# A change to a kernel

A Trainium2 kernel in Tile for eight cores. Each change is traced through the code before it is run; then its result is given, and at the end why.

## The inputs

From the reference program:

~~~python
D_MODEL = 2048
BATCH = 1
SEQ = 256
DEPTH = 1
MIX_W = D_MODEL
DN_HEADS = 8
DN_HEAD_DIM = MIX_W // (2 * DN_HEADS)
DN_W = DN_HEADS * DN_HEAD_DIM
SB_HEADS = 8
SB_HEAD_DIM = MIX_W // (2 * SB_HEADS)
SB_W = SB_HEADS * SB_HEAD_DIM
CONV_K = 4
DN_CHUNK = 64
SB_BLOCK = 128
D_FF = ((8 * D_MODEL // 3 + 255) // 256) * 256
PLE_DIM = 256
RMS_EPS = 1e-6
L2_EPS = 1e-6
IN_SIZES = (DN_W, DN_W, DN_W, DN_W, DN_HEADS, DN_HEADS, SB_W, SB_W, SB_W)
IN_COLS = sum(IN_SIZES)
IN_SPLITS = tuple(int(s) for s in np.cumsum(IN_SIZES)[:-1])
kernel_name = "hybrid_deltanet_stickbreaking_macaron_block"
_drawn_inputs = setup_float32
def setup_float32(seed: int = 0) -> dict:
    key = jax.random.key(0)
    ks = jax.random.split(key, 24)
    f32 = jnp.float32
    nrm = lambda k, shape, fan_in: jax.random.normal(k, shape, f32) * (fan_in ** -0.5)
    gain = lambda k, shape: 1.0 + 0.02 * jax.random.normal(k, shape, f32)
    dt = jnp.exp(jax.random.uniform(ks[20], (DEPTH, DN_HEADS), f32, np.log(1e-3), np.log(1e-1)))
    return {
        "x": jax.random.normal(ks[0], (BATCH, SEQ, D_MODEL), f32),
        "p": jax.random.normal(ks[1], (DEPTH, BATCH, SEQ, PLE_DIM), f32),
        "ffn1_norm": gain(ks[2], (DEPTH, D_MODEL)),
        "ffn1_w_gu": nrm(ks[3], (DEPTH, D_MODEL, 2 * D_FF), D_MODEL),
        "ffn1_w_down": nrm(ks[4], (DEPTH, D_FF, D_MODEL), D_FF),
        "mix_norm": gain(ks[5], (DEPTH, D_MODEL)),
        "w_in": nrm(ks[6], (DEPTH, D_MODEL, IN_COLS), D_MODEL),
        "dn_conv": nrm(ks[7], (DEPTH, CONV_K, 3 * DN_W), CONV_K),
        "dn_a_log": jnp.log(jax.random.uniform(ks[8], (DEPTH, DN_HEADS), f32, 1.0, 16.0)),
        "dn_dt_bias": dt + jnp.log(-jnp.expm1(-dt)),
        "dn_out_norm": gain(ks[9], (DEPTH, DN_HEAD_DIM)),
        "w_out": nrm(ks[10], (DEPTH, MIX_W, D_MODEL), MIX_W),
        "ffn2_norm": gain(ks[11], (DEPTH, D_MODEL)),
        "ffn2_w_gu": nrm(ks[12], (DEPTH, D_MODEL, 2 * D_FF), D_MODEL),
        "ffn2_w_down": nrm(ks[13], (DEPTH, D_FF, D_MODEL), D_FF),
        "ple_norm": gain(ks[14], (DEPTH, D_MODEL)),
        "ple_w_gate": nrm(ks[15], (DEPTH, D_MODEL, D_MODEL), D_MODEL),
        "ple_w_proj": nrm(ks[16], (DEPTH, PLE_DIM, D_MODEL), PLE_DIM),
        "final_norm": gain(ks[17], (D_MODEL,)),
    }
def setup_float32(seed=0):
    import zlib
    import numpy as np
    out = dict(_drawn_inputs(seed))
    spreads = {}
    factors = {'ffn1_norm': 6.215,
     'mix_norm': 3.966,
     'dn_out_norm': 22.244,
     'ffn2_norm': 22.129,
     'ple_norm': 200.0,
     'final_norm': 22.538,
     'ple_w_gate': 30.872,
     'p': 8.0,
     'ple_w_proj': 8.0}
    for name, (base, spread) in spreads.items():
        noise = np.random.default_rng([zlib.crc32(name.encode()), seed]).standard_normal(out[name].shape)
        drawn = base * np.exp(spread * noise) if base else spread * noise
        out[name] = __import__('jax').numpy.asarray(drawn.astype(out[name].dtype))
    for name, factor in factors.items():
        out[name] = (out[name] * factor).astype(out[name].dtype)
    return out
def setup_inputs():
    return {k: jnp.asarray(v).astype(jnp.bfloat16) for k, v in setup_float32(0).items()}
~~~

## The kernel

This version passes the check below.

~~~python
import contextlib
import ml_dtypes
import numpy as np
from concourse import bass, mybir
BF = mybir.dt.bfloat16
HF = mybir.dt.float16
F32 = mybir.dt.float32
OP = mybir.AluOpType
AF = mybir.ActivationFunctionType
ALL8 = ("core_a", "core_b", "hbm")
GROUPS = [list(range(8))]
D = 2048
FF = 704
NEG = -1.0e30
PAY = 129
ASC = 2.0 ** -4
OSC = 2.0 ** -4
FSC = 2.0 ** -8
NSC = (2.0 ** -2, 2.0 ** -6, 2.0 ** -11)
MM = 0.07
B = {"T4": 4, "RX": 2, "F2": 4, "S1": 5, "SH": 12, "H2": 12}
def input_shard_spec():
    return {
        "ffn1_w_down": (None, ALL8, None),
        "ffn2_w_down": (None, ALL8, None),
        "mix_norm": (None, ALL8),
        "ffn2_norm": (None, ALL8),
        "ple_norm": (None, ALL8),
        "w_out": (None, None, ALL8),
        "ple_w_gate": (None, None, ALL8),
        "ple_w_proj": (None, None, ALL8),
        "final_norm": (ALL8,),
    }
def _constants():
    i = np.arange(128)
    p, f = i[:, None], i[None, :]
    c = {}
    c["ident"] = (p == f)
    c["triu"] = (p <= f)
    c["ntril"] = -1.0 * (p >= f)
    c["nones"] = -np.ones((128, 128))
    c["negL"] = np.where(p > f, 0.0, NEG)
    c["negU"] = np.where(p < f, 0.0, NEG)
    c["negUi"] = np.where(p <= f, 0.0, NEG)
    c["mU"] = (p < f)
    prev = 1
    for b in (2, 8, 32, 128):
        c["m%d" % b] = -1.0 * (((p // b) == (f // b)) & ((p // prev) != (f // prev)))
        prev = b
    names = list(c)
    return names, np.concatenate([c[n].astype(np.float32) for n in names], axis=1)
class Ev:
    def __init__(self):
        self.t = None
class Order:
    def __init__(self):
        self.now = 0.0
        self.free = {"pe": 0.0, "pool": 0.0, "dma": 0.0}
        self.ev = {}
        self.q = []
    def e(self, name):
        return self.ev.setdefault(name, Ev())
    def set(self, name, dt=0.0):
        self.e(name).t = self.now + dt
    def use(self, res, dur):
        s = max(self.now, self.free[res])
        self.free[res] = s + dur
        return s + dur - self.now
    def add(self, gen, t=0.0):
        self.q.append([t, len(self.q), gen, None])
    def run(self):
        while self.q:
            best = None
            for it in self.q:
                if it[3] is not None:
                    if it[3].t is None:
                        continue
                    it[0] = max(it[0], it[3].t)
                    it[3] = None
                if best is None or (it[0], it[1]) < (best[0], best[1]):
                    best = it
            assert best is not None, "stuck"
            self.now = best[0]
            try:
                y = next(best[2])
            except StopIteration:
                self.q.remove(best)
                continue
            if isinstance(y, str):
                best[3] = self.e(y)
            else:
                best[0] = self.now + y
def kernel(tc, ins, outs):
    with contextlib.ExitStack() as st:
        _body(tc, ins, outs[0], st)
def _body(tc, ins, out, st):
    nc = tc.nc
    V, S, G, T = nc.vector, nc.scalar, nc.gpsimd, nc.tensor
    names, cdata = _constants()
    cdram = nc.inline_tensor(cdata.astype(ml_dtypes.bfloat16), name="kconst")
    pid = nc.sync.partition_id()
    pool = st.enter_context(tc.sbuf_pool(name="sb", bufs=1))
    wk = st.enter_context(tc.sbuf_pool(name="wk", bufs=2))
    pp = st.enter_context(tc.psum_pool(name="ps", bufs=8))
    st.enter_context(tc.manual_schedule())
    O = Order()
    SYNC = mybir.DependencyInfo(mybir.DependencyClass.Sync, mybir.DependencyReason.DATA)
    def psum():
        return pp.tile([128, 512], F32, tag="ps", name="ps")
    def s1(n="s1"):
        return wk.tile([128, 256], F32, tag="S1", bufs=B["S1"], name=n)
    def sh(n="sh", dt=F32):
        return wk.tile([128, 128], dt, tag="SH", bufs=B["SH"], name=n)
    def h2(n="h2"):
        return wk.tile([128, 2, 128], HF, tag="H2", bufs=B["H2"], name=n)
    def f2(n="f2"):
        return wk.tile([128, 512], F32, tag="F2", bufs=B["F2"], name=n)
    def col(n):
        return wk.tile([128, 1], F32, tag="c_" + n, name=n)
    def flat(ap):
        return ap.rearrange("p c f -> p (c f)")
    S.preload_act_table_set("natural_log_exp_and_others")
    ident_bf = pool.tile([128, 128], BF, name="ident_bf")
    cst = pool.tile([128, len(names) * 128], F32, name="cst")
    x_sb = pool.tile([128, 2, D], BF, tag="X8", name="x_sb")
    xTa = pool.tile([128, 2, 16, 128], HF, tag="XT", name="xTa")
    xs = pool.tile([128, 2, 256], BF, name="xs")
    wi = pool.tile([128, 16, 6, 128], BF, name="wi")
    wv = pool.tile([128, 16, 130], BF, name="wv")
    hT = [pool.tile([128, 2, 128], F32, name="hT%d" % h) for h in range(2)]
    eps6 = pool.tile([128, 1], F32, name="eps6")
    V.memset(eps6[:], 1e-6)
    ones_bf = pool.tile([128, 128], BF, name="ones_bf")
    V.memset(ones_bf[:], 1.0)
    ones_f = pool.tile([128, 1], F32, name="ones_f")
    V.memset(ones_f[:], 1.0)
    n1r = pool.tile([16, 128], BF, name="n1r")
    n1 = pool.tile([128, 16], F32, name="n1")
    rows = pool.tile([32, 128], BF, name="rows")
    V.memset(rows[:], 0.0)
    rowsT = pool.tile([128, 32], F32, name="rowsT")
    hp = pool.tile([128, 2], BF, name="hp")
    p_sb = pool.tile([128, 2, 256], BF, name="p_sb")
    wpj = pool.tile([128, 2, 256], BF, name="wpj")
    fbc = pool.tile([128, 256], BF, name="fbc")
    pre = pool.tile([128, 3, 260], HF, name="pre")
    V.memset(pre[:, :, 0:3], 0.0)
    kT = pool.tile([128, 2, 128], HF, name="kT")
    qT = pool.tile([128, 2, 128], HF, name="qT")
    skT = pool.tile([128, 2, 128], HF, name="skT")
    sqT = pool.tile([128, 2, 128], HF, name="sqT")
    sv = pool.tile([128, 2, 128], HF, name="sv")
    state = pool.tile([128, 128], HF, name="state")
    diag = pool.tile([128, 3, 4, 128], BF, name="diag")
    ident_h = pool.tile([128, 128], HF, name="ident_h")
    ident_s = pool.tile([128, 128], HF, name="ident_s")
    nws = pool.tile([128, 3, 2], F32, name="nws")
    hpf = pool.tile([128, 2], F32, name="hpf")
    nA = pool.tile([128, 1], F32, name="nA")
    pph = pool.tile([128, 2, 256], F32, name="pph")
    W = {}
    def C(n):
        k = names.index(n)
        return cst[:, k * 128:(k + 1) * 128]
    epsn = {}
    for sc in NSC + (FSC, 1.0):
        t = pool.tile([128, 1], F32, name="epsn%d" % len(epsn))
        V.memset(t[:], 1e-6 * sc * sc)
        epsn[sc] = t
    def rstd_col(src, sc, nm):
        r = col(nm)
        S.activation(r[:], src, AF.Ln, scale=sc * sc / D, bias=epsn[sc][:])
        S.activation(r[:], r[:], AF.Exp, scale=-0.5)
        return r
    def bcast_col(c, nm):
        ps = psum()
        T.matmul(ps[:, 0:128], c.to_broadcast([128, 128]), C("ident"), start=True, stop=True)
        r = sh(nm)
        V.tensor_copy(r[:], ps[:, 0:128])
        return r
    hist = []
    def ld(o, i, us, lag=None):
        d = nc.sync.dma_start(out=o, in_=i)
        if lag and len(hist) >= lag:
            tc.add_manual_dep(d.ins, hist[-lag].ins.name, SYNC, reason="bounded dma queue")
        if us >= 0.5:
            hist.append(d)
        return O.use("dma", us)
    xr = ins["x"][0].rearrange("(t p) d -> p t d", p=128)
    win = ins["w_in"][0].rearrange("(a p) n -> p a n", p=128)
    def loads():
        ld(ident_bf[:], cdram[:, 0:128], 0.1)
        ld(x_sb[:, 0], xr[:, 0], 1.6)
        d = ld(n1r[:], ins["ffn1_norm"][0].rearrange("(a p) -> a p", p=128), 0.1)
        O.set("x0", d + 2.0)
        yield 0.4
        W["gu1"] = []
        wg = ins["ffn1_w_gu"][0].rearrange("(a p) n -> p a n", p=128)
        for i in range(4):
            t = pool.tile([128, 4, 2 * FF], BF, tag="w1_%d" % i, name="w1_1_%d" % i)
            for o in range(2):
                d = ld(t[:, :, o * FF:(o + 1) * FF], wg[:, 4 * i:4 * i + 4, bass.ds(pid * FF + o * 8 * FF, FF)], 2.185)
            W["gu1"].append(t)
            O.set("gu1_%d" % i, d + 2.0)
            if i == 0:
                d = ld(x_sb[:, 1], xr[:, 1], 1.6)
                O.set("x1", d + 2.0)
                yield 0.1
        cb = wk.tile([128, len(names) * 128], BF, tag="T4", bufs=B["T4"], name="cb")
        W["cb"] = cb
        d = ld(cb[:], cdram[:], 1.2)
        O.set("cst", d + 2.0)
        W["dn1"] = []
        wd = ins["ffn1_w_down"][0]
        for q in range(4):
            t = pool.tile([128, 6, 512], BF, tag="w2_%d" % q, name="w2_1_%d" % q)
            ld(t[:, 0:5], wd[0:640, q * 512:(q + 1) * 512].rearrange("(a p) n -> p a n", p=128), 1.986)
            d = ld(t[0:64, 5], wd[640:704, q * 512:(q + 1) * 512], 0.2)
            W["dn1"].append(t)
            O.set("dn1_%d" % q, d + 2.0)
        yield 8.0
        ld(xs[:], xr[:, :, bass.ds(pid * 256, 256)], 0.4)
        for j, n in enumerate(("mix_norm", "ffn2_norm", "ple_norm")):
            ld(rows[2 * j:2 * j + 2, :], ins[n][0].rearrange("(c p) -> c p", p=128), 0.06)
        for c in range(3):
            ld(rows[6 + 4 * c:10 + 4 * c, :], ins["dn_conv"][0][:, bass.ds(pid * 128 + c * 1024, 128)], 0.06)
        ld(rows[18:19, :], ins["dn_out_norm"][0:1, :], 0.06)
        ld(hp[:, 0:1], ins["dn_a_log"][0:1, bass.ds(pid, 1)].to_broadcast([128, 1]), 0.06)
        d = ld(hp[:, 1:2], ins["dn_dt_bias"][0:1, bass.ds(pid, 1)].to_broadcast([128, 1]), 0.06)
        O.set("small", d + 2.0)
        offs = [0, 1024, 2048, 3072, 4112, 5136]
        def wib(c):
            for hh in range(2):
                ld(wi[:, 8 * hh:8 * hh + 8, c], win[:, 8 * hh:8 * hh + 8, bass.ds(pid * 128 + offs[c], 128)], 1.456, lag=3)
        wib(1)
        yield 0.1
        wib(0)
        yield 0.1
        with nc.allow_non_contiguous_dma(reason="two columns of w_in"):
            ld(wv[:, :, 128:129], win[:, :, bass.ds(pid + 4096, 1)], 0.9, lag=3)
            ld(wv[:, :, 129:130], win[:, :, bass.ds(pid + 4104, 1)], 0.9, lag=3)
        for hh in range(2):
            ld(wv[:, 8 * hh:8 * hh + 8, 0:128], win[:, 8 * hh:8 * hh + 8, bass.ds(pid * 128 + 6160, 128)], 1.456, lag=3)
        yield 0.1
        for c in (2, 3, 5, 4):
            wib(c)
            yield 0.1
        ld(p_sb[:], ins["p"][0, 0].rearrange("(t p) d -> p t d", p=128), 0.4)
        ld(wpj[:], ins["ple_w_proj"][0].rearrange("(a p) n -> p a n", p=128), 0.4)
        ld(fbc[:], ins["final_norm"][:].rearrange("(o n) -> o n", o=1).to_broadcast([128, 256]), 0.2)
        O.set("wp", 2.0)
        yield "gu1done"
        W["wo"] = wo = pool.tile([128, 16, 256], BF, tag="XT", name="wo")
        for hh in range(2):
            ld(wo[:, 8 * hh:8 * hh + 8], ins["w_out"][0].rearrange("(a p) n -> p a n", p=128)[:, 8 * hh:8 * hh + 8], 1.6, lag=3)
        wg = ins["ffn2_w_gu"][0].rearrange("(a p) n -> p a n", p=128)
        W["gu2"] = []
        for i in range(4):
            t = pool.tile([128, 4, 2 * FF], BF, tag="w1_%d" % i, name="w1_2_%d" % i)
            for o in range(2):
                for hh in range(2):
                    d = ld(t[:, 2 * hh:2 * hh + 2, o * FF:(o + 1) * FF],
                           wg[:, 4 * i + 2 * hh:4 * i + 2 * hh + 2, bass.ds(pid * FF + o * 8 * FF, FF)], 1.1, lag=3)
            W["gu2"].append(t)
            O.set("gu2_%d" % i, d + 2.0)
            yield 0.1
        yield "dn1done"
        W["dn2"] = []
        wd = ins["ffn2_w_down"][0]
        for q in range(4):
            t = pool.tile([128, 6, 512], BF, tag="w2_%d" % q, name="w2_2_%d" % q)
            ld(t[:, 0:2], wd[0:256, q * 512:(q + 1) * 512].rearrange("(a p) n -> p a n", p=128), 0.8, lag=3)
            ld(t[:, 2:5], wd[256:640, q * 512:(q + 1) * 512].rearrange("(a p) n -> p a n", p=128), 1.2, lag=3)
            d = ld(t[0:64, 5], wd[640:704, q * 512:(q + 1) * 512], 0.2)
            W["dn2"].append(t)
            O.set("dn2_%d" % q, d + 2.0)
            yield 0.1
        W["wgt"] = wgt = pool.tile([128, 16, 256], BF, tag="X8", name="wgt")
        for hh in range(2):
            d = ld(wgt[:, 8 * hh:8 * hh + 8], ins["ple_w_gate"][0].rearrange("(a p) n -> p a n", p=128)[:, 8 * hh:8 * hh + 8], 1.6, lag=3)
        O.set("wgt", d + 2.0)
    def misc():
        yield "cst"
        V.tensor_copy(cst[:], W["cb"][:])
        V.tensor_copy(ident_h[:], ident_bf[:])
        V.tensor_scalar(ident_s[:], ident_bf[:], 1.0 / ASC, None, OP.mult)
        O.set("cst_ok", 2.0)
        yield "small"
        ps = psum()
        pb = ps[:].bitcast(BF)
        T.transpose(pb[:, 0:32], rows[:], ident_bf[0:32, 0:32])
        for h in range(2):
            for c in range(2):
                T.transpose(pb[:, 128 + h * 256 + c * 128:256 + h * 256 + c * 128], xs[:, h, c * 128:(c + 1) * 128], ident_bf[:])
        V.tensor_copy(rowsT[:], pb[:, 0:32])
        for h in range(2):
            V.tensor_copy(flat(hT[h][:]), pb[:, 128 + h * 256:384 + h * 256])
        O.set("res", 1.5)
        for j in range(3):
            V.tensor_scalar(nws[:, j], rowsT[:, 2 * j:2 * j + 2], NSC[j], None, OP.mult)
        for c in range(3):
            for k in range(4):
                V.tensor_scalar(diag[:, c, k], ident_bf[:], rowsT[:, 6 + 4 * c + k:7 + 4 * c + k], None, OP.mult)
        V.tensor_copy(hpf[:], hp[:])
        S.activation(nA[:], hpf[:, 0:1], AF.Exp)
        V.tensor_scalar(nA[:], nA[:], -1.0, None, OP.mult)
        yield "wp"
        pT = wk.tile([128, 2, 256], BF, tag="S1", bufs=B["S1"], name="pT")
        ps = psum()
        pb = ps[:].bitcast(BF)
        for t in range(2):
            for a in range(2):
                T.transpose(pb[:, (a * 2 + t) * 128:(a * 2 + t + 1) * 128], p_sb[:, t, a * 128:(a + 1) * 128], ident_bf[:])
        V.tensor_copy(flat(pT[:]), pb[:, 0:512])
        ps = psum()
        for t in range(2):
            for a in range(2):
                T.matmul(ps[:, t * 256:(t + 1) * 256], pT[:, a, t * 128:(t + 1) * 128], wpj[:, a], start=a == 0, stop=a == 1)
        V.tensor_copy(flat(pph[:]), ps[:])
    def ffn_banks():
        return [psum() for _ in range(3)]
    def ffn_k(banks, w, k, rhs):
        tg = lambda f: banks[0][:, f * 128:(f + 1) * 128] if f < 4 else banks[1][:, 0:128]
        tu = lambda f: banks[2][:, f * 128:(f + 1) * 128] if f < 4 else banks[1][:, 128:256]
        wt, kk = w[k // 4], k % 4
        a, z = k == 0, k == 15
        kw = dict(stop=z, skip_group_check=True)
        for f in range(5):
            T.matmul(tg(f), wt[:, kk, f * 128:(f + 1) * 128], rhs, start=a and f in (0, 4), **kw)
            T.matmul(tu(f), wt[:, kk, FF + f * 128:FF + (f + 1) * 128], rhs, start=a and f == 0, **kw)
        T.matmul(banks[1][0:64, 256:384], wt[:, kk, 640:704], rhs, start=False, **kw)
        T.matmul(banks[1][64:128, 256:384], wt[:, kk, FF + 640:FF + 704], rhs, start=False, **kw)
    def ffn_act(banks, rbc):
        act = wk.tile([128, 6, 128], HF, tag="act", name="act")
        pieces = [(banks[0][:, 0:512], banks[2][:, 0:512], 0, 128, 0, 4),
                  (banks[1][:, 0:128], banks[1][:, 128:256], 0, 128, 4, 5),
                  (banks[1][0:64, 256:384], banks[1][64:128, 256:384], 64, 64, 5, 6)]
        hold = []
        for pg, pu, ub, n_, f0, f1 in pieces:
            n = (f1 - f0) * 128
            r3 = lambda ap: ap.rearrange("p (a f) -> p a f", f=128)
            bc = lambda b0: rbc[b0:b0 + n_, :].unsqueeze(1).to_broadcast([n_, f1 - f0, 128])
            g = f2("fg") if n == 512 else sh("fg")
            u = f2("fu") if n == 512 else sh("fu")
            s = f2("fs") if n == 512 else sh("fs")
            g, u, s = g[0:n_, 0:n], u[0:n_, 0:n], s[0:n_, 0:n]
            V.tensor_tensor(r3(g), r3(pg), bc(0), OP.mult)
            V.tensor_scalar(g, g, -40.0, None, OP.max)
            S.activation(s, g, AF.Exp, scale=-1.0)
            V.scalar_tensor_tensor(r3(u), r3(pu), 0.5 * ASC, bc(ub), OP.mult, OP.mult)
            S.activation(s, s, AF.Ln, bias=1.0)
            V.tensor_tensor(u, u, g, OP.mult)
            S.activation(s, s, AF.Exp, scale=-1.0)
            hold.append((u, s, n_, f0, f1))
            yield 1.6 if n == 512 else 0.6
        for u, s, n_, f0, f1 in hold:
            V.tensor_tensor(flat(act[0:n_, f0:f1]), u, s, OP.mult)
        yield 1.0
        return act
    def ffn_down(which, act):
        snd = wk.tile([128, 16, 128], HF, tag="T4", bufs=B["T4"], name="snd")
        for q in range(4):
            yield "dn%d_%d" % (which, q)
            ps = psum()
            wt = W["dn%d" % which][q]
            for m in range(4):
                for f in range(6):
                    kp = 128 if f < 5 else 64
                    T.matmul(ps[:, m * 128:(m + 1) * 128], wt[0:kp, f, m * 128:(m + 1) * 128], act[0:kp, f, :], start=f == 0, stop=f == 5)
            yield O.use("pe", 24 * MM)
            dst = flat(snd[:, q * 4:(q + 1) * 4])
            (V.tensor_copy if q % 2 == 0 else S.copy)(dst, ps[:])
        return snd
    def exch_rs(snd, h, nm):
        rcv = wk.tile([128, 8, 2, 128], HF, tag="RX", bufs=B["RX"], name="rsr" + nm)
        with tc.collective(replica_groups=GROUPS, shared_outs=[rcv[:]], sems=1) as cc:
            cc.remote_dma_broadcast_einops(rcv[:], snd[:].rearrange("p (s c) f -> p s c f", c=2), remote_sem=cc.sems[0],
                                           rearrange="R p S c f -> S p R c f")
            cc.wait_inc(cc.sems[0], 16, acquire=[rcv[:]])
        yield O.use("pool", 4.0)
        ps = psum()
        for r in range(8):
            T.matmul(ps[:, 0:256], ident_s[:], flat(rcv[:, r]), start=r == 0, stop=r == 7)
        yield O.use("pe", 16 * MM) + 0.4
        V.tensor_tensor(flat(hT[h][:]), ps[:, 0:256], flat(hT[h][:]), OP.add)
    def exch_ag(h, j, nm):
        pay = wk.tile([128, PAY], F32, tag="pay", name="pay" + nm)
        sq = s1("hsq")
        S.activation(sq[:], flat(hT[h][:]), AF.Square)
        V.tensor_tensor(pay[:, 0:128].bitcast(HF).rearrange("p (c f) -> p c f", c=2), hT[h][:],
                        nws[:, j].unsqueeze(2).to_broadcast([128, 2, 128]), OP.mult)
        yield 0.7
        ps = psum()
        for c in range(2):
            T.matmul(ps[:, 0:1], sq[:, c * 128:(c + 1) * 128], ones_f[:], start=c == 0, stop=c == 1)
        yield 0.5
        V.tensor_copy(pay[:, 128:129], ps[:, 0:1])
        rcv = wk.tile([128, 8, PAY], F32, tag="agr", name="agr" + nm)
        with tc.collective(replica_groups=GROUPS, shared_outs=[rcv[:]], sems=1) as cc:
            cc.remote_dma_broadcast_einops(rcv[:], pay[:], remote_sem=cc.sems[0], repeat="R p f -> S p R f")
            cc.wait_inc(cc.sems[0], 16, acquire=[rcv[:]])
        yield O.use("pool", 4.0)
        return rcv
    def rstd_of(rcv, sc):
        ss = col("nss")
        V.reduce_sum(ss[:], rcv[:, :, 128:129], axis=mybir.AxisListType.XY)
        return rstd_col(ss[:], sc, "nr")
    def rhs_ag(rcv):
        return lambda k: rcv[:, k // 2, (k % 2) * 64:(k % 2) * 64 + 64].bitcast(HF)
    R = {}
    def ffn1(h):
        yield "x%d" % h
        if h == 0:
            ps = psum()
            pb = ps[:].bitcast(BF)
            T.transpose(pb[:, 0:16], n1r[:], ident_bf[0:16, 0:16])
            V.tensor_copy(n1[:], pb[:, 0:16])
        for b in range(2):
            ps = psum()
            pb = ps[:].bitcast(BF)
            for a in range(8):
                k = b * 8 + a
                T.transpose(pb[:, a * 128:(a + 1) * 128], x_sb[:, h, k * 128:(k + 1) * 128], ident_bf[:])
            yield O.use("pe", 1.0)
            V.tensor_tensor(xTa[:, h, b * 8:(b + 1) * 8], pb.rearrange("p (a f) -> p a f", f=128),
                            n1[:, b * 8:(b + 1) * 8].unsqueeze(2).to_broadcast([128, 8, 128]), OP.mult)
        sq = wk.tile([128, D], BF, tag="T4", bufs=B["T4"], name="xsq")
        ss = col("xss")
        S.activation(sq[:], x_sb[:, h], AF.Square, accum_out=ss[:])
        r = rstd_col(ss[:], 1.0, "xr")
        banks = ffn_banks()
        for i in range(4):
            yield "gu1_%d" % i
            if h == 1:
                yield "g1a_%d" % i
            for k in range(4 * i, 4 * i + 4):
                ffn_k(banks, W["gu1"], k, xTa[:, h, k])
            yield O.use("pe", 48 * MM)
            if h == 0:
                O.set("g1a_%d" % i)
        if h == 1:
            O.set("gu1done")
        yield "cst_ok"
        rbc = bcast_col(r[:], "rbc1")
        act = yield from ffn_act(banks, rbc)
        snd = yield from ffn_down(1, act)
        if h == 1:
            O.set("dn1done")
        yield "res"
        yield from exch_rs(snd, h, "a%d" % h)
        R["m", h] = yield from exch_ag(h, 0, "a%d" % h)
        O.set("m%d" % h)
    M = {}
    def inproj(h):
        yield "m%d" % h
        if h == 1:
            yield "ip0"
        rcv = R["m", h]
        rhs = rhs_ag(rcv)
        rc = rstd_of(rcv, NSC[0])
        M["rc", h] = rc
        def blk(ps, off, c):
            for k in range(16):
                T.matmul(ps[:, off:off + 128], wi[:, k, c], rhs(k), start=k == 0, stop=k == 15)
        psA = psum()
        blk(psA, 128, 1)
        M["rbc", h] = bcast_col(rc[:], "rbcm")
        blk(psA, 0, 0)
        M["psA", h] = psA
        yield O.use("pe", 32 * MM)
        O.set("qk%d" % h)
        psV = psum()
        for k in range(16):
            T.matmul(psV[:, 0:130], rhs(k), wv[:, k], start=k == 0, stop=k == 15)
        M["psV", h] = psV
        yield O.use("pe", 16 * MM)
        O.set("ab%d" % h)
        psB = psum()
        blk(psB, 0, 2)
        yield O.use("pe", 16 * MM)
        blk(psB, 128, 3)
        M["psB", h] = psB
        yield O.use("pe", 16 * MM)
        O.set("vz%d" % h)
        pss = psum()
        blk(pss, 128, 5)
        yield O.use("pe", 16 * MM)
        blk(pss, 0, 4)
        M["pss", h] = pss
        yield O.use("pe", 16 * MM)
        O.set("sb%d" % h)
        O.set("ip%d" % h)
    def sigmoid(y, x):
        S.activation(y, x, AF.Exp, scale=-1.0)
        S.activation(y, y, AF.Ln, bias=1.0)
        S.activation(y, y, AF.Exp, scale=-1.0)
    def gates(h):
        yield "ab%d" % h
        psV, rc = M["psV", h], M["rc", h]
        ab = wk.tile([128, 2], F32, tag="ab", name="ab")
        V.tensor_scalar(ab[:], psV[:, 128:130], rc[:], None, OP.mult)
        ea = wk.tile([128, 2], F32, tag="ea", name="ea")
        x1 = col("x1")
        V.tensor_tensor(x1[:], ab[:, 0:1], hpf[:, 1:2], OP.add)
        S.activation(ea[:, 0:1], x1[:], AF.Abs)
        V.tensor_scalar(ea[:, 1:2], ab[:, 1:2], -40.0, None, OP.max)
        V.tensor_scalar(sv[:, h], psV[:, 0:128], rc[:], None, OP.mult)
        yield 0.6
        S.activation(ea[:], ea[:], AF.Exp, scale=-1.0)
        S.activation(ea[:], ea[:], AF.Ln, bias=1.0)
        beta = M["beta", h] = col("beta")
        S.activation(beta[:], ea[:, 1:2], AF.Exp, scale=-1.0)
        yield 0.6
        gl = col("gl")
        V.scalar_tensor_tensor(gl[:], x1[:], 0.0, ea[:, 0:1], OP.max, OP.add)
        V.tensor_tensor(gl[:], gl[:], nA[:], OP.mult)
        yield 0.4
        psg = psum()
        T.matmul(psg[:, 256:257], C("triu"), gl[:], start=True, stop=True)
        T.matmul(psg[:, 0:128], gl[:].to_broadcast([128, 128]), C("triu"), start=True, stop=True)
        T.matmul(psg[:, 128:256], beta[:].to_broadcast([128, 128]), C("ident"), start=True, stop=True)
        yield 0.9
        gb = M["gb", h] = wk.tile([128, 257], F32, tag="gb", name="gb")
        V.tensor_copy(gb[:], psg[:, 0:257])
        gneg = M["gneg", h] = col("gneg")
        V.tensor_scalar(gneg[:], gb[:, 256:257], -1.0, None, OP.mult)
        dd = M["dd", h] = wk.tile([128, 3, 128], F32, tag="dd", name="dd")
        kn = names.index("negU")
        V.tensor_tensor(dd[:, 1:3], gb[:, 0:128].unsqueeze(1).to_broadcast([128, 2, 128]),
                        cst[:, kn * 128:(kn + 2) * 128].rearrange("p (a f) -> p a f", a=2), OP.add)
        V.scalar_tensor_tensor(dd[:, 0], gb[:, 0:128], -1.0, C("negL"), OP.mult, OP.add)
        yield 0.9
        S.activation(dd[:, 1:3], dd[:, 1:3], AF.Exp, bias=gneg[:])
        S.activation(dd[:, 0], dd[:, 0], AF.Exp, bias=gb[:, 256:257])
        yield 0.8
        dmU = M["dmU", h] = wk.tile([128, 4, 128], HF, tag="dmU", name="dmU")
        km = names.index("m2")
        V.tensor_tensor(dmU[:], dd[:, 1].unsqueeze(1).to_broadcast([128, 4, 128]),
                        cst[:, km * 128:(km + 4) * 128].rearrange("p (a f) -> p a f", a=4), OP.mult)
        dmL = M["dmL", h] = sh("dmL")
        V.tensor_tensor(dmL[:], dd[:, 0], C("m2"), OP.mult)
        yield 0.8
        if h == 1:
            eg = M["eg"] = col("eg")
            S.activation(eg[:], gb[:, 256:257], AF.Exp)
            nb = M["nb"] = col("nb")
            V.tensor_scalar(nb[:], beta[:], -1.0, None, OP.mult)
            qe = M["qe"] = sh("qe")
            S.activation(qe[:], gb[:, 0:128], AF.Exp)
        else:
            el = M["el"] = col("el")
            S.activation(el[:], gneg[:], AF.Exp, bias=gb[:, 127:128])
        O.set("gates%d" % h)
    def vz(h):
        yield "vz%d" % h
        psB, rbc = M["psB", h], M["rbc", h]
        V.tensor_tensor(pre[:, 2, 3 + h * 128:131 + h * 128], psB[:, 0:128], rbc[:], OP.mult)
        zz = sh("zz")
        V.tensor_tensor(zz[:], psB[:, 128:256], rbc[:], OP.mult)
        yield 0.6
        psc = psum()
        for k in range(4):
            T.matmul(psc[:, 0:128], diag[:, 2, k], pre[:, 2, h * 128 + k:h * 128 + k + 128], start=k == 0, stop=k == 3)
        yield 0.5
        xc = s1("xcv")
        V.tensor_scalar(xc[:, 0:128], psc[:, 0:128], -40.0, None, OP.max)
        V.tensor_scalar(xc[:, 128:256], zz[:], -40.0, None, OP.max)
        yield 0.4
        y = s1("yv")
        sigmoid(y[:], xc[:])
        yield 1.1
        yv = sh("yvs", HF)
        V.tensor_tensor(yv[:], y[:, 0:128], xc[:, 0:128], OP.mult)
        zs = M["zs", h] = sh("zs")
        V.scalar_tensor_tensor(zs[:], xc[:, 128:256], rowsT[:, 18:19], y[:, 128:256], OP.mult, OP.mult)
        yield 0.5
        pst = psum()
        ptb = pst[:].bitcast(HF)
        T.transpose(ptb[:, 0:128], yv[:], ident_h[:])
        yield 0.4
        vt = M["vt", h] = sh("vt", HF if h == 0 else F32)
        yield "gates%d" % h
        if h == 0:
            V.tensor_scalar(vt[:], ptb[:, 0:128], M["beta", h][:], None, OP.mult)
        else:
            V.tensor_copy(vt[:], ptb[:, 0:128])
        O.set("vt%d" % h)
    def dn(h):
        yield "qk%d" % h
        psA, rbc = M["psA", h], M["rbc", h]
        V.tensor_tensor(pre[:, 0:2, 3 + h * 128:131 + h * 128], psA[:, 0:256].rearrange("p (c f) -> p c f", c=2),
                        rbc[:].unsqueeze(1).to_broadcast([128, 2, 128]), OP.mult)
        yield 0.6
        psc = psum()
        for c in range(2):
            for k in range(4):
                T.matmul(psc[:, c * 128:(c + 1) * 128], diag[:, c, k], pre[:, c, h * 128 + k:h * 128 + k + 128], start=k == 0, stop=k == 3)
        yield O.use("pe", 0.6) + 0.3
        xc = s1("xc")
        V.tensor_scalar(xc[:], psc[:, 0:256], -40.0, None, OP.max)
        yield 0.5
        y = s1("y")
        sigmoid(y[:], xc[:])
        yield 1.2
        ys = h2("ys")
        V.tensor_tensor(flat(ys[:]), y[:], xc[:], OP.mult)
        sq2 = wk.tile([128, 256], BF, tag="H2", bufs=B["H2"], name="sq2")
        V.tensor_tensor(sq2[:], flat(ys[:]), flat(ys[:]), OP.mult)
        yield 0.8
        psn = psum()
        T.matmul(psn[:, 0:256], ones_bf[:], sq2[:], start=True, stop=True)
        yield 0.5
        rn = s1("rn")
        S.activation(rn[:], psn[:, 0:256], AF.Ln, bias=eps6[:])
        S.activation(rn[:], rn[:], AF.Exp, scale=-0.5)
        yield 0.9
        V.tensor_tensor(kT[:, h], ys[:, 1], rn[:, 128:256], OP.mult)
        yield "gates%d" % h
        gb, dd = M["gb", h], M["dd", h]
        kb = sh("kb", HF)
        V.tensor_tensor(kb[:], kT[:, h], gb[:, 128:256], OP.mult)
        V.scalar_tensor_tensor(qT[:, h], ys[:, 0], 128.0 ** -0.5, rn[:, 0:128], OP.mult, OP.mult)
        yield 0.7
        psG = psum()
        T.matmul(psG[:, 128:256], kT[:, h], kb[:], start=True, stop=True)
        T.matmul(psG[:, 0:128], kb[:], kT[:, h], start=True, stop=True)
        psQ = psum()
        T.matmul(psQ[:, 0:128], kT[:, h], qT[:, h], start=True, stop=True)
        yield 0.6
        LU = wk.tile([128, 4, 128], HF, tag="LU", name="LU")
        TS = h2("ts")
        P0 = sh("P0")
        V.tensor_tensor(P0[:], psG[:, 0:128], M["dmL", h][:], OP.mult)
        V.tensor_tensor(LU[:], psG[:, 128:256].unsqueeze(1).to_broadcast([128, 4, 128]), M["dmU", h][:], OP.mult)
        V.tensor_tensor(TS[:, 0], P0[:], C("ident"), OP.add)
        V.tensor_tensor(TS[:, 1], LU[:, 0], C("ident"), OP.add)
        yield 1.3
        for l in range(1, 4):
            last = l == 3
            Lt = LU[:, l]
            p1 = psum()
            T.matmul(p1[:, 0:128], Lt, TS[:, 0], start=True, stop=True)
            T.matmul(p1[:, 128:256], TS[:, 0], Lt, start=True, stop=True)
            yield 0.5
            E = h2("E")
            V.tensor_copy(flat(E[:]), p1[:, 0:256])
            if l == 1:
                at = M["at", h] = sh("at", HF)
                V.tensor_tensor(at[:], psQ[:, 0:128], dd[:, 2], OP.mult)
            yield 0.5
            pf = psum()
            T.matmul(pf[:, 0:128], E[:, 1], E[:, 0], start=True, stop=True)
            p2 = psum()
            if not last:
                T.matmul(p2[:, 0:128], TS[:, 1], E[:, 0], start=True, stop=True)
            T.matmul(p2[:, 128:256], E[:, 0], TS[:, 1], start=True, stop=True)
            yield 0.5
            F = sh("F", HF)
            S.copy(F[:], pf[:, 0:128])
            X = h2("X")
            if not last:
                V.tensor_tensor(flat(X[:]), p2[:, 0:256], flat(TS[:]), OP.add)
            else:
                V.tensor_tensor(X[:, 1], p2[:, 128:256], TS[:, 1], OP.add)
            yield 0.5
            p3 = psum()
            if not last:
                T.matmul(p3[:, 0:128], X[:, 1], F[:], start=True, stop=True)
            T.matmul(p3[:, 128:256], F[:], X[:, 1], start=True, stop=True)
            yield 0.5
            TS = h2("ts")
            if not last:
                V.tensor_tensor(flat(TS[:]), p3[:, 0:256], flat(X[:]), OP.add)
            else:
                V.tensor_tensor(TS[:, 1], p3[:, 128:256], X[:, 1], OP.add)
            yield 0.5
        yield "vt%d" % h
        vt = M["vt", h]
        if h == 0:
            Rr = vt
            pk = psum()
            pkb = pk[:].bitcast(HF)
            T.transpose(pkb[:, 0:128], kT[:, 0], ident_h[:])
            ktm = sh("ktm", HF)
            S.copy(ktm[:], pkb[:, 0:128])
        else:
            yield "state"
            psk = psum()
            T.matmul(psk[:, 0:128], kT[:, 1], state[:], start=True, stop=True)
            qeb = sh("qeb", HF)
            V.tensor_tensor(qeb[:], M["qe"][:], qT[:, 1], OP.mult)
            r0 = sh("r0")
            V.scalar_tensor_tensor(r0[:], psk[:, 0:128], M["eg"][:], vt[:], OP.mult, OP.subtract)
            Rr = sh("R", HF)
            V.tensor_scalar(Rr[:], r0[:], M["nb"][:], None, OP.mult)
            yield 0.8
        psv2 = psum()
        T.matmul(psv2[:, 0:128], TS[:, 1], Rr[:], start=True, stop=True)
        pso = psum()
        if h == 1:
            T.matmul(pso[:, 0:128], state[:], qeb[:], start=True, stop=False)
        yield 0.4
        vn = sh("vn", HF)
        V.tensor_copy(vn[:], psv2[:, 0:128])
        yield 0.4
        T.matmul(pso[:, 0:128], vn[:], M["at", h][:], start=h == 0, stop=True)
        if h == 0:
            vs = sh("vs", HF)
            V.tensor_scalar(vs[:], psv2[:, 0:128], M["el"][:], None, OP.mult)
        yield 0.4
        osq = sh("osq", BF)
        S.activation(osq[:], pso[:, 0:128], AF.Square)
        if h == 0:
            psS = psum()
            T.matmul(psS[:, 0:128], ktm[:], vs[:], start=True, stop=True)
            V.tensor_copy(state[:], psS[:, 0:128])
            O.set("state", 0.5)
        yield 0.4
        psr = psum()
        T.matmul(psr[:, 0:128], ones_bf[:], osq[:], start=True, stop=True)
        yield 0.4
        ro = sh("ro")
        S.activation(ro[:], psr[:, 0:128], AF.Ln, scale=1.0 / 128, bias=eps6[:])
        S.activation(ro[:], ro[:], AF.Exp, scale=-0.5)
        yield 0.7
        yield "sbdone%d" % h
        V.scalar_tensor_tensor(ro[:], ro[:], OSC, M["zs", h][:], OP.mult, OP.mult)
        V.tensor_tensor(M["opay", h][:, 0], pso[:, 0:128], ro[:], OP.mult)
        yield 0.6
        orc = wk.tile([128, 8, 2, 128], HF, tag="RX", bufs=B["RX"], name="orc%d" % h)
        with tc.collective(replica_groups=GROUPS, shared_outs=[orc[:]], sems=1) as cc:
            cc.remote_dma_broadcast_einops(orc[:], M["opay", h][:], remote_sem=cc.sems[0], repeat="R p c f -> S p R c f")
            cc.wait_inc(cc.sems[0], 16, acquire=[orc[:]])
        yield O.use("pool", 4.0)
        psw = psum()
        wo = W["wo"]
        for m in range(2):
            for k in range(16):
                T.matmul(psw[:, m * 128:(m + 1) * 128], wo[:, k, m * 128:(m + 1) * 128], orc[:, k % 8, k // 8], start=k == 0, stop=k == 15)
        yield O.use("pe", 32 * MM) + 0.3
        V.scalar_tensor_tensor(flat(hT[h][:]), psw[:, 0:256], 1.0 / OSC, flat(hT[h][:]), OP.mult, OP.add)
        R["f", h] = yield from exch_ag(h, 1, "b%d" % h)
        O.set("f%d" % h)
    def sb(h):
        yield "sb%d" % h
        pss, rbc = M["pss", h], M["rbc", h]
        V.tensor_tensor(skT[:, h], pss[:, 128:256], rbc[:], OP.mult)
        V.scalar_tensor_tensor(sqT[:, h], pss[:, 0:128], 128.0 ** -0.5, rbc[:], OP.mult, OP.mult)
        opay = M["opay", h] = wk.tile([128, 2, 128], HF, tag="opay", name="opay")
        yield 0.7
        nb_ = h + 1
        n = nb_ * 128
        psz = psum()
        for b in range(nb_):
            T.matmul(psz[:, b * 128:(b + 1) * 128], skT[:, b], sqT[:, h], start=b == 0, stop=False, skip_group_check=True)
        yield 0.5
        az = s1("az")
        S.activation(az[:, 0:n], psz[:, 0:n], AF.Abs)
        S.activation(az[:, 0:n], az[:, 0:n], AF.Exp, scale=-1.0)
        yield 0.7
        S.activation(az[:, 0:n], az[:, 0:n], AF.Ln, bias=1.0)
        yield 0.4
        sp = s1("sp")
        V.scalar_tensor_tensor(sp[:, 0:n], psz[:, 0:n], 0.0, az[:, 0:n], OP.max, OP.add)
        V.tensor_tensor(sp[:, n - 128:n], sp[:, n - 128:n], C("mU"), OP.mult)
        yield 0.8
        for b in range(nb_):
            T.matmul(psz[:, b * 128:(b + 1) * 128], C("ntril"), sp[:, b * 128:(b + 1) * 128], start=False, stop=True, skip_group_check=True)
            if b < nb_ - 1:
                T.matmul(psz[:, b * 128:(b + 1) * 128], C("nones"), sp[:, n - 128:n], start=False, stop=True, skip_group_check=True)
        yield 1.0
        la = s1("la")
        V.scalar_tensor_tensor(la[:, n - 128:n], psz[:, n - 128:n], 0.0, C("negU"), OP.min, OP.add)
        if nb_ == 2:
            V.tensor_scalar(la[:, 0:128], psz[:, 0:128], 0.0, None, OP.min)
        yield 0.5
        aT = wk.tile([128, 256], HF, tag="H2", bufs=B["H2"], name="aT")
        S.activation(aT[:, 0:n], la[:, 0:n], AF.Exp)
        yield 0.5
        psa = psum()
        for b in range(nb_):
            T.matmul(psa[:, 0:128], sv[:, b], aT[:, b * 128:(b + 1) * 128], start=b == 0, stop=b == nb_ - 1)
        yield 0.5
        S.activation(opay[:, 1], psa[:, 0:128], AF.Copy, scale=OSC)
        O.set("sbdone%d" % h)
    def ffn2(h):
        yield "f%d" % h
        if h == 1:
            yield "gu2a"
        rcv = R["f", h]
        rc = rstd_of(rcv, NSC[1])
        rhs = rhs_ag(rcv)
        banks = ffn_banks()
        for k in range(16):
            if k % 4 == 0:
                yield "gu2_%d" % (k // 4)
            ffn_k(banks, W["gu2"], k, rhs(k))
            yield O.use("pe", 12 * MM)
            if k == 3:
                rbc = bcast_col(rc[:], "rbc2")
        if h == 0:
            O.set("gu2a")
        act = yield from ffn_act(banks, rbc)
        snd = yield from ffn_down(2, act)
        yield from exch_rs(snd, h, "c%d" % h)
        R["p", h] = yield from exch_ag(h, 2, "c%d" % h)
        pst = psum()
        for c in range(2):
            T.transpose(pst[:, c * 128:(c + 1) * 128], hT[h][:, c], C("ident"))
        htm = s1("htm")
        V.tensor_copy(htm[:], pst[:, 0:256])
        rcv = R["p", h]
        rc = rstd_of(rcv, NSC[2])
        rhs = rhs_ag(rcv)
        yield "wgt"
        psz = psum()
        for k in range(16):
            T.matmul(psz[:, 0:256], rhs(k), W["wgt"][:, k], start=k == 0, stop=k == 15)
        yield O.use("pe", 32 * MM) + 0.3
        th = s1("th")
        V.tensor_scalar(th[:], psz[:, 0:256], rc[:], -40.0, OP.mult, OP.max)
        sigmoid(th[:], th[:])
        yield 1.6
        V.tensor_tensor(th[:], th[:], pph[:, h], OP.mult)
        V.tensor_tensor(htm[:], htm[:], th[:], OP.add)
        yield 0.8
        pay = wk.tile([128, PAY], F32, tag="pay", name="payf%d" % h)
        sq = s1("hsqf")
        ssf = col("ssf")
        S.activation(sq[:], htm[:], AF.Square, accum_out=ssf[:])
        V.scalar_tensor_tensor(pay[:, 0:128].bitcast(HF), htm[:], FSC, fbc[:], OP.mult, OP.mult)
        V.tensor_copy(pay[:, 128:129], ssf[:])
        yield 0.6
        rcv = wk.tile([128, 8, PAY], F32, tag="agr", name="agrf%d" % h)
        with tc.collective(replica_groups=GROUPS, shared_outs=[rcv[:]], sems=1) as cc:
            cc.remote_dma_broadcast_einops(rcv[:], pay[:], remote_sem=cc.sems[0], repeat="R p f -> S p R f")
            cc.wait_inc(cc.sems[0], 16, acquire=[rcv[:]])
        yield O.use("pool", 4.0)
        rf = rstd_of(rcv, FSC)
        ob = wk.tile([128, 8, 256], BF, tag="T4", bufs=B["T4"], name="ob")
        V.tensor_scalar(ob[:], rcv[:, :, 0:128].bitcast(HF), rf[:], None, OP.mult)
        nc.sync.dma_start(out=out[0, h * 128:(h + 1) * 128, :], in_=ob[:].rearrange("p r f -> p (r f)"))
    O.add(loads())
    for g in (ffn1, inproj, dn, gates, vz, sb, ffn2):
        O.add(g(0))
    O.add(misc())
    for g in (ffn1, inproj, dn, gates, vz, sb, ffn2):
        O.add(g(1))
    O.run()
~~~

## The check

Each version is built for the chip and then run in the instruction-level simulator with its race detector on. The run must end, and the outputs must be finite and agree with the reference within bounds. A version can fail by a data race, a semaphore race, a deadlock, NaN or inf, wrong values, a read of memory that it has not written, or a refusal by the build. The simulator fills memory that was never written with NaN and refuses most reads of bytes that still belong to an earlier tile. Tile gives a tile its slot at its first write; tiles of one tag take their slots in the order in which the code first writes them, while other ready work may be reordered; a deadlock over slots is found when the kernel is built. The race detector takes semaphore waits and drains, with what follows from them, as order. Queue order serves between TensorE's matmuls and transposes, except in the row-tile case below; on another engine it does not order a compute instruction's write after an earlier compute instruction's read, whatever the distance. It also counts as data races, when nothing orders them, two engines on one PSUM bank and 32-partition quadrant, reads included; two matmuls from different row tiles of one tiling mode into one bank and quadrant; and two Pool instructions in which different Q7 cores both read or both write the same 16 partitions, the cores being counted from each operand's start partition. A wait on an engine's compute instruction covers its earlier compute instructions. Most reads of SBUF or PSUM bytes last written under another tensor's name are refused, padding included.

## Change 1, to the kernel above

~~~diff
--- before.py
+++ after.py
@@ -214,6 +214,7 @@
         wd = ins["ffn1_w_down"][0]
         for q in range(4):
             t = pool.tile([128, 6, 512], BF, tag="w2_%d" % q, name="w2_1_%d" % q)
+            V.memset(t[64:128, 5], 0.0)
             ld(t[:, 0:5], wd[0:640, q * 512:(q + 1) * 512].rearrange("(a p) n -> p a n", p=128), 1.986)
             d = ld(t[0:64, 5], wd[640:704, q * 512:(q + 1) * 512], 0.2)
             W["dn1"].append(t)
@@ -231,7 +232,8 @@
         offs = [0, 1024, 2048, 3072, 4112, 5136]
         def wib(c):
             for hh in range(2):
-                ld(wi[:, 8 * hh:8 * hh + 8, c], win[:, 8 * hh:8 * hh + 8, bass.ds(pid * 128 + offs[c], 128)], 1.456, lag=3)
+                d = ld(wi[:, 8 * hh:8 * hh + 8, c], win[:, 8 * hh:8 * hh + 8, bass.ds(pid * 128 + offs[c], 128)], 1.456, lag=3)
+            O.set("wi%d" % c, d + 2.0)
         wib(1)
         yield 0.1
         wib(0)
@@ -240,15 +242,16 @@
             ld(wv[:, :, 128:129], win[:, :, bass.ds(pid + 4096, 1)], 0.9, lag=3)
             ld(wv[:, :, 129:130], win[:, :, bass.ds(pid + 4104, 1)], 0.9, lag=3)
         for hh in range(2):
-            ld(wv[:, 8 * hh:8 * hh + 8, 0:128], win[:, 8 * hh:8 * hh + 8, bass.ds(pid * 128 + 6160, 128)], 1.456, lag=3)
+            d = ld(wv[:, 8 * hh:8 * hh + 8, 0:128], win[:, 8 * hh:8 * hh + 8, bass.ds(pid * 128 + 6160, 128)], 1.456, lag=3)
+        O.set("wv", d + 2.0)
         yield 0.1
         for c in (2, 3, 5, 4):
             wib(c)
             yield 0.1
         ld(p_sb[:], ins["p"][0, 0].rearrange("(t p) d -> p t d", p=128), 0.4)
         ld(wpj[:], ins["ple_w_proj"][0].rearrange("(a p) n -> p a n", p=128), 0.4)
-        ld(fbc[:], ins["final_norm"][:].rearrange("(o n) -> o n", o=1).to_broadcast([128, 256]), 0.2)
-        O.set("wp", 2.0)
+        d = ld(fbc[:], ins["final_norm"][:].rearrange("(o n) -> o n", o=1).to_broadcast([128, 256]), 0.2)
+        O.set("wp", d + 2.0)
         yield "gu1done"
         W["wo"] = wo = pool.tile([128, 16, 256], BF, tag="XT", name="wo")
         for hh in range(2):
@@ -269,6 +272,7 @@
         wd = ins["ffn2_w_down"][0]
         for q in range(4):
             t = pool.tile([128, 6, 512], BF, tag="w2_%d" % q, name="w2_2_%d" % q)
+            V.memset(t[64:128, 5], 0.0)
             ld(t[:, 0:2], wd[0:256, q * 512:(q + 1) * 512].rearrange("(a p) n -> p a n", p=128), 0.8, lag=3)
             ld(t[:, 2:5], wd[256:640, q * 512:(q + 1) * 512].rearrange("(a p) n -> p a n", p=128), 1.2, lag=3)
             d = ld(t[0:64, 5], wd[640:704, q * 512:(q + 1) * 512], 0.2)
@@ -328,10 +332,10 @@
         for f in range(5):
             T.matmul(tg(f), wt[:, kk, f * 128:(f + 1) * 128], rhs, start=a and f in (0, 4), **kw)
             T.matmul(tu(f), wt[:, kk, FF + f * 128:FF + (f + 1) * 128], rhs, start=a and f == 0, **kw)
-        T.matmul(banks[1][0:64, 256:384], wt[:, kk, 640:704], rhs, start=False, **kw)
-        T.matmul(banks[1][64:128, 256:384], wt[:, kk, FF + 640:FF + 704], rhs, start=False, **kw)
+        T.matmul(banks[1][:, 256:384], wt[:, kk].rearrange("p (b f) -> p b f", b=2)[:, :, 640:704], rhs, start=False, **kw)
     def ffn_act(banks, rbc):
         act = wk.tile([128, 6, 128], HF, tag="act", name="act")
+        V.memset(act[64:128, 5], 0.0)
         pieces = [(banks[0][:, 0:512], banks[2][:, 0:512], 0, 128, 0, 4),
                   (banks[1][:, 0:128], banks[1][:, 128:256], 0, 128, 4, 5),
                   (banks[1][0:64, 256:384], banks[1][64:128, 256:384], 64, 64, 5, 6)]
@@ -365,8 +369,7 @@
             wt = W["dn%d" % which][q]
             for m in range(4):
                 for f in range(6):
-                    kp = 128 if f < 5 else 64
-                    T.matmul(ps[:, m * 128:(m + 1) * 128], wt[0:kp, f, m * 128:(m + 1) * 128], act[0:kp, f, :], start=f == 0, stop=f == 5)
+                    T.matmul(ps[:, m * 128:(m + 1) * 128], wt[:, f, m * 128:(m + 1) * 128], act[:, f, :], start=f == 0, stop=f == 5)
             yield O.use("pe", 24 * MM)
             dst = flat(snd[:, q * 4:(q + 1) * 4])
             (V.tensor_copy if q % 2 == 0 else S.copy)(dst, ps[:])
@@ -463,28 +466,35 @@
             for k in range(16):
                 T.matmul(ps[:, off:off + 128], wi[:, k, c], rhs(k), start=k == 0, stop=k == 15)
         psA = psum()
+        yield "wi1"
         blk(psA, 128, 1)
         M["rbc", h] = bcast_col(rc[:], "rbcm")
+        yield "wi0"
         blk(psA, 0, 0)
         M["psA", h] = psA
         yield O.use("pe", 32 * MM)
         O.set("qk%d" % h)
+        yield "wv"
         psV = psum()
         for k in range(16):
             T.matmul(psV[:, 0:130], rhs(k), wv[:, k], start=k == 0, stop=k == 15)
         M["psV", h] = psV
         yield O.use("pe", 16 * MM)
         O.set("ab%d" % h)
+        yield "wi2"
         psB = psum()
         blk(psB, 0, 2)
         yield O.use("pe", 16 * MM)
+        yield "wi3"
         blk(psB, 128, 3)
         M["psB", h] = psB
         yield O.use("pe", 16 * MM)
         O.set("vz%d" % h)
+        yield "wi5"
         pss = psum()
         blk(pss, 128, 5)
         yield O.use("pe", 16 * MM)
+        yield "wi4"
         blk(pss, 0, 4)
         M["pss", h] = pss
         yield O.use("pe", 16 * MM)
~~~

### Trace

1. The hunks in order.
 - `loads`, ffn1: `V.memset(t[64:128, 5], 0.0)` on each `w2_q` tile (bf16 [128,6,512]) before its DMAs.
 - `wib`: keeps `d` and sets events `wi0`..`wi5`.
 - `wv`: keeps `d` and sets event `wv`. `wp` is now set at `d + 2.0` instead of `2.0`.
 - `loads`, ffn2: the same memset on each `w2_2_q`.
 - `ffn_k`: two 64-column tail matmuls become one of 128 columns into `banks[1][:, 256:384]`, with a three-dimensional stationary operand.
 - `ffn_act`: `V.memset(act[64:128, 5], 0.0)`, tag `act`, 2 slots.
 - `ffn_down`: K is 128 for f = 5 too.
 - `inproj`: yields on the new events.

2. The ffn1 memset. `t` has shape [128,6,512], so `t[64:128, 5]` is 64 partitions × 512 bf16, starting at partition 64. The DMAs write `t[:, 0:5]` and `t[0:64, 5]`. The three writes are disjoint and together fill the tile. The memset becomes the first write and takes the slot. For `w2_1_q` the slot is fresh, so nothing is waited for.

3. The ffn2 memset. Could VectorE block on the old `w2_q` tile for ever? The code is emitted after `yield "dn1done"`, set by `ffn1(1)` after `ffn_down(1, act)`. By then all 24 matmuls of each q, for both halves, are already emitted. They depend on `act` and `snd` work that also stands earlier in the VectorE and ScalarE streams. The memset therefore waits only on earlier code, with no cycle. The later reads of `wt[64:128, 5]` meet bytes written under the name `w2_2_q`, not leftovers of `w2_1_q`.

4. Events in `wib`. Each c in (1, 0, 2, 3, 5, 4) is called once, so `wi0`..`wi5` are all set, and so is `wv`. All of this precedes `yield "gu1done"`, and nothing in `loads` up to there waits on `inproj`. "stuck" cannot follow. The `lag=3` dependences are unchanged.

5. Does the new timing alter the emission order, so that more tiles of one tag are live than there are slots? DMA clock: 1.8 after the x loads; `gu1` and `x1` end at 20.88; `cb` 22.08; `dn1` 30.82; small rows 31.76. Then `wi1` ends 34.68, `wi0` 37.59, `wv` 42.30, `wi2` 45.21, `wi3` 48.12, `wi5` 51.03, `wi4` 53.95, `fbc` 54.95. Adding 2.0, the last `wi` event is at 55.95 and `wp` is at 56.95.

6. The time of `m0`. PE is shared between the halves: `ffn1(0)` finishes its fourth gu group at 30.33 and `ffn_act` at 34.13. With `ffn1(1)` holding PE until 37.05, the down groups end at 38.73, 40.41, 42.09 and 45.45. The reduce exchange ends at 49.45. PE is free at 50.49, so the sum ends at 52.01. The gather is requested at 53.21, but the pool is taken by half 1 until 54.49, so `m0` is 58.49. That is after 55.95, so every new yield in `inproj` resumes at the same instant.

7. A yield at the same instant could still let another generator in. Ties go to the lower index. After `O.set("qk0")` the generator yields "wv" at the same time; `dn(0)` has index 3 and `inproj(0)` index 2, so `inproj(0)` goes on as before. For `inproj(1)`, index 10, `sb(0)` wakes at the same time as `ip0`, and with its lower index it runs first in both versions. No lower generator wakes from an event set between the new yields and the next matmuls, short of a numerical coincidence. `psA = psum()` before `yield "wi1"` holds no bank, since a slot is taken at first write.

8. `wp` moves the tail of `misc` from 33.76 to 56.95. It takes one `S1` tile (5 slots) and two PSUM banks, one after the other, with no yield inside. At 56.95 `inproj(0)` has not begun. Half 1 is in `exch_ag`: its `hsq` matmuls were emitted at about 56.71, and its one PSUM tile awaits the copy at about 57.21. So one PSUM tile and no `S1` tile with later accesses are live, far below 8 and 5. `pph` is read only in `ffn2`, much later. No slot deadlock comes from the move.

9. The merged matmul. `wt[:, kk]` is [128, 1408]; split with b=2 it is [128, 2, 704], and `[:, :, 640:704]` is [128, 2, 64]. Column j < 64 is offset 640 + j (gate); column 64 + j is 704 + 640 + j = `FF + 640 + j` (up). The output rows 0..63 are gate and 64..127 up, exactly what the piece `(banks[1][0:64, 256:384], banks[1][64:128, 256:384], 64, 64, 5, 6)` reads.

10. Is that operand legal? The Trainium skill, in its SBUF page, gives an operand as a start address with step/count pairs of up to four dimensions, partitions from dim 0 alone. Here dim 0 steps one row, and the later steps (704 and 1) stay within the partition's 5632 elements. Stationary columns number 128, the moving operand 128. The builder's own shape rule for `lhsT` is not printed, and remains a small risk.

11. Accumulation bits. At k = 0, `tg(4)` has start True and M = 128, which clears bank 1 on all four quadrants. `tu(4)` and the tail have start False, in columns 128:256 and 256:384, and overwrite; k = 1..15 add. The PSUM page says `first_mm` clears the whole 2 KiB bank on the quadrants written, which covers rows 64..127. No later start falls into the bank during the group. All are full-row matmuls, so no row-tile pair arises.

12. `act`. The memset covers partitions 64..127 of block 5; `flat(act[0:n_, f0:f1])` writes 128 partitions for blocks 0..4 and partitions 0..63 for block 5. All of `act` is written. Does the earlier first write cost a slot? Four tiles use two slots: half 0, half 1, then ffn2's two. The third is first written only in `ffn2(0)`, after `f0`, when half 0's down matmuls are long emitted; the fourth likewise follows half 1's. No cycle.

13. `ffn_down`. For f = 5, `wt[:, 5, ...]` rows 64..127 are zero and `act[64:128, 5]` is zero, so the extra 64 terms add 0·0, with no NaN. The dtypes are the former pair, bf16 weights and fp16 activations. Tile tracks memset, DMA and matmul through the tiles, so the reads wait for both writers.

14. Weighing. Emission order barely changes, every newly read byte has a writer under its own name, and the merged tail lands where it is read. The riskiest new access is the K = 128 read of block 5, closed by `V.memset(t[64:128, 5], 0.0)` and `V.memset(act[64:128, 5], 0.0)`. The one residue is whether the builder takes the three-dimensional stationary operand. The forecast is a pass.

Verdict before the run: it passes the check (chance of passing: 89 in 100).

### Result

The version was refused by the build.

~~~text
AssertionError: matmul: the stationary operand (lhsT) lowers to [[5632, 128], [704, 2], [1, 64]], which must be a [K, M] pattern with exactly one free dimension (got 3 dims including the partition dim); slice or rearrange lhsT so its free dims merge (the compiler back end: "RHS AP can only have one free dimension")
~~~

## Trying a fix

The build refuses the merged tail matmul in `ffn_k`. Its `lhsT`, `wt[:, kk].rearrange("p (b f) -> p b f", b=2)[:, :, 640:704]`, lowers to [[5632, 128], [704, 2], [1, 64]]: 5632 is the row of the [128, 4, 1408] weight tile, and the gate and up tails of 64 columns stand 704 apart. The steps 704 and 1 cannot merge, so two free dimensions remain where one is allowed. Step 10 left this rule open. A repair can make both tails adjacent, gate first. Splitting the matmul again would undo the merge. The loads can place the columns instead: gate at 0:704, up tail at 704:768, the other 640 up columns at 768:1408. Both the ffn1 and ffn2 loads feed `ffn_k`, so both change, and `tu(f)` reads from 768.

~~~diff
--- before.py
+++ after.py
@@ -199,6 +199,6 @@
         for i in range(4):
             t = pool.tile([128, 4, 2 * FF], BF, tag="w1_%d" % i, name="w1_1_%d" % i)
-            for o in range(2):
-                d = ld(t[:, :, o * FF:(o + 1) * FF], wg[:, 4 * i:4 * i + 4, bass.ds(pid * FF + o * 8 * FF, FF)], 2.185)
+            for c0, s0, n, us in ((0, 0, FF, 2.185), (768, 8 * FF, 640, 1.986), (704, 8 * FF + 640, 64, 0.199)):
+                d = ld(t[:, :, c0:c0 + n], wg[:, 4 * i:4 * i + 4, bass.ds(pid * FF + s0, n)], us)
             W["gu1"].append(t)
             O.set("gu1_%d" % i, d + 2.0)
@@ -261,8 +261,8 @@
         for i in range(4):
             t = pool.tile([128, 4, 2 * FF], BF, tag="w1_%d" % i, name="w1_2_%d" % i)
-            for o in range(2):
+            for c0, s0, n, us in ((0, 0, FF, 1.1), (768, 8 * FF, 640, 1.0), (704, 8 * FF + 640, 64, 0.1)):
                 for hh in range(2):
-                    d = ld(t[:, 2 * hh:2 * hh + 2, o * FF:(o + 1) * FF],
-                           wg[:, 4 * i + 2 * hh:4 * i + 2 * hh + 2, bass.ds(pid * FF + o * 8 * FF, FF)], 1.1, lag=3)
+                    d = ld(t[:, 2 * hh:2 * hh + 2, c0:c0 + n],
+                           wg[:, 4 * i + 2 * hh:4 * i + 2 * hh + 2, bass.ds(pid * FF + s0, n)], us, lag=3)
             W["gu2"].append(t)
             O.set("gu2_%d" % i, d + 2.0)
@@ -332,6 +332,6 @@
         for f in range(5):
             T.matmul(tg(f), wt[:, kk, f * 128:(f + 1) * 128], rhs, start=a and f in (0, 4), **kw)
-            T.matmul(tu(f), wt[:, kk, FF + f * 128:FF + (f + 1) * 128], rhs, start=a and f == 0, **kw)
-        T.matmul(banks[1][:, 256:384], wt[:, kk].rearrange("p (b f) -> p b f", b=2)[:, :, 640:704], rhs, start=False, **kw)
+            T.matmul(tu(f), wt[:, kk, 768 + f * 128:768 + (f + 1) * 128], rhs, start=a and f == 0, **kw)
+        T.matmul(banks[1][:, 256:384], wt[:, kk, 640:768], rhs, start=False, **kw)
     def ffn_act(banks, rbc):
         act = wk.tile([128, 6, 128], HF, tag="act", name="act")
~~~

`wt[:, kk, 640:768]` has one free dimension of 128 contiguous columns, gate tail then up tail, so the output rows stay as `ffn_act` reads them. The three loads cover 0:1408 without overlap, and the last source column is 4928 + 6272 + 64 = 11264. Modelled DMA totals stay the same, so emission order should too. The new risk is the 128-byte runs, the added DMAs, or a fault in the zero-padded K = 128 path that the refusal hid. A pass is likely. Chance of passing: 88 in 100.

The patched version passed the check.

The run bears out the cause and the patch cures the fault for the check: the tail stays one matmul. No run was made on a chip, and no hunk was tested alone. It costs 12 more DMAs, in runs of 64 columns. A separate tile for both tails would also do, if it fits. "the last source column is 11264" is false: that is the exclusive end. "The three loads" are six per ffn2 tile.

## Why change 1 failed

The deciding rule comes from the build's message: the stationary operand of a matmul must be a [K, M] pattern "with exactly one free dimension". Before the change the two tail matmuls took plain slices, `wt[:, kk, 640:704]` and `wt[:, kk, FF + 640:FF + 704]`, each one contiguous run, so the distance between the tails did not matter.

On a chip. The build refuses this version, so no program exists and nothing reaches a chip.

The trace in hindsight. Step 10 went wrong. It had the right steps, "(704 and 1)", and accepted them because an operand's access pattern may have up to four dimensions with partitions from dim 0. That is the general encoding; it says nothing of what a matmul demands of its stationary side, and the step filled the gap with "a small risk".

The printed code offered evidence: each other `T.matmul` stationary operand is a plain slice, a flat tile or a broadcast with one free dimension. Step 14 repeated the point as a "residue" but named the K = 128 read of block 5 as the riskiest access.

The column arithmetic of step 9 holds, and so do the bit rules of step 11. In step 5 `wi5` ends at 51.036, which rounds to 51.04 and not 51.03. The pass of the patched version, which keeps the K = 128 read and all three memset lines, showed no second fault.

To carry over. When two matmuls are merged by giving the stationary operand a strided view, write out its lowered pattern and check that the free dimensions merge into one; here two runs of 64 at a step of 704 did not. A general limit on operand dimensions does not settle what this operand allows.
